# A change to a kernel

A Trainium2 kernel in raw Bass. Each change is traced through the code before it is run; then its result is given, and at the end why.

## The inputs

From the reference program:

~~~python
D_MODEL = 1024
BATCH = 1
SEQ = 1024
DEPTH = 1
DEC_BATCH = 8
DEC_SEQ = 4
PAST_LEN = 2048
PAGE_SIZE = 128
ATT_HEADS = 8
ATT_HEAD_DIM = 64
KV_HEADS = 2
ATT_GROUP = ATT_HEADS // KV_HEADS
ATT_WIDTH = ATT_HEADS * ATT_HEAD_DIM
ROPE_THETA = 500000.0
ATT_ROPE_DIMS = ATT_HEAD_DIM // 4
IDX_HEADS = 8
IDX_DIM = 64
IDX_ROPE_DIMS = IDX_DIM // 4
TOPK_MAX = 256
Q_BLOCK = 128
RET_HEADS = 4
RET_HEAD_DIM = 128
RET_WIDTH = RET_HEADS * RET_HEAD_DIM
RET_ROPE_THETA = 10000.0
RET_CHUNK = 128
MIX_WIDTH = ATT_WIDTH + RET_WIDTH
PEER_HEADS = 8
PEER_NKEYS = 128
PEER_EXPERTS = PEER_NKEYS * PEER_NKEYS
PEER_KEY_DIM = 128
PEER_HALF = PEER_KEY_DIM // 2
PEER_TOPK = 16
PEER_BLOCK = 128
NORM_EPS = 1e-6
GN_EPS = 1e-6
IN_SPLITS = (ATT_WIDTH, KV_HEADS * ATT_HEAD_DIM, KV_HEADS * ATT_HEAD_DIM,
             IDX_HEADS * IDX_DIM, IDX_DIM, IDX_HEADS,
             RET_WIDTH, RET_WIDTH, RET_WIDTH, RET_WIDTH)
IN_WIDTH = sum(IN_SPLITS)
F32 = jnp.float32
def setup_inputs(seed: int = 0) -> dict:
    key = jax.random.key(seed)
    ks = jax.random.split(key, 20)
    n_pages = PAST_LEN // PAGE_SIZE
    n_used = DEC_BATCH * n_pages
    n_phys = n_used + (n_used + 3) // 4
    perm = jax.random.permutation(ks[0], n_phys)[:n_used]
    page_table = perm.reshape(DEC_BATCH, n_pages).astype(jnp.int32)
    nrm = jax.random.normal
    return {
        'x_prompt': nrm(ks[1], (BATCH, SEQ, D_MODEL), F32),
        'x_sample': nrm(ks[2], (DEC_BATCH, DEC_SEQ, D_MODEL), F32),
        'cache_k': nrm(ks[3], (DEPTH, n_phys, PAGE_SIZE, KV_HEADS, ATT_HEAD_DIM), F32),
        'cache_v': nrm(ks[4], (DEPTH, n_phys, PAGE_SIZE, KV_HEADS, ATT_HEAD_DIM), F32),
        'cache_idx_k': nrm(ks[5], (DEPTH, n_phys, PAGE_SIZE, IDX_DIM), F32),
        'state_ret': nrm(ks[6], (DEPTH, DEC_BATCH, RET_HEADS, RET_HEAD_DIM, RET_HEAD_DIM), F32),
        'page_table': page_table,
        'norm_attn_w': 1.0 + 0.02 * nrm(ks[7], (DEPTH, D_MODEL), F32),
        'w_in': nrm(ks[8], (DEPTH, D_MODEL, IN_WIDTH), F32) * D_MODEL ** -0.5,
        'ret_gn_w': 1.0 + 0.02 * nrm(ks[9], (DEPTH, RET_WIDTH), F32),
        'w_out': nrm(ks[10], (DEPTH, MIX_WIDTH, D_MODEL), F32) * MIX_WIDTH ** -0.5,
        'norm_ffn_w': 1.0 + 0.02 * nrm(ks[11], (DEPTH, D_MODEL), F32),
        'peer_w_q': nrm(ks[12], (DEPTH, D_MODEL, PEER_HEADS * PEER_KEY_DIM), F32) * D_MODEL ** -0.5,
        'peer_sub_keys_1': nrm(ks[13], (DEPTH, PEER_NKEYS, PEER_HALF), F32) * PEER_HALF ** -0.5,
        'peer_sub_keys_2': nrm(ks[14], (DEPTH, PEER_NKEYS, PEER_HALF), F32) * PEER_HALF ** -0.5,
        'peer_u': nrm(ks[15], (DEPTH, PEER_EXPERTS, D_MODEL), F32) * D_MODEL ** -0.5,
        'peer_v': nrm(ks[16], (DEPTH, PEER_EXPERTS, D_MODEL), F32) * PEER_HEADS ** -0.5,
        'final_norm_w': 1.0 + 0.02 * nrm(ks[17], (D_MODEL,), F32),
    }
def setup_inputs(seed=0):
    import zlib
    import numpy as np
    out = dict(_drawn_inputs(seed))
    spreads = {}
    factors = {'ret_gn_w': 8.938, 'final_norm_w': 23.421, 'norm_ffn_w': 10.518, 'cache_k': 2.831}
    for name, (base, spread) in spreads.items():
        noise = np.random.default_rng([zlib.crc32(name.encode()), seed]).standard_normal(out[name].shape)
        drawn = base * np.exp(spread * noise) if base else spread * noise
        out[name] = jnp.asarray(drawn.astype(out[name].dtype))
    for name, factor in factors.items():
        out[name] = (out[name] * factor).astype(out[name].dtype)
    return out
~~~

## The kernel

This version passes the check below. Parts that the changes do not touch are left out, as marked.

~~~python
from contextlib import ExitStack
import numpy as np
import concourse.bass as bass
from concourse import mybir
F32 = mybir.dt.float32
I32 = mybir.dt.int32
U32 = mybir.dt.uint32
ALU = mybir.AluOpType
ACT = mybir.ActivationFunctionType
AX = mybir.AxisListType
P = 128
D = 1024
KC = D // P
SEQ = 1024
NB, NT = 8, 4
NS = NB * NT
PAST = 2048
PAGE = 128
TILES = SEQ // P
# ... lines 20 to 24 left out
HCS = 5
HA, HD, KVH = 8, 64, 2
HI = 8
HR, RD = 4, 128
QA, KA, VA, QI, KI, WI, QR, KR, VR, GR = 0, 512, 640, 768, 1280, 1344, 1352, 1864, 2376, 2888
INW = 3400
# ... lines 31 to 33 left out
PH, PK, NKEY, EXPERTS = 8, 16, 128, 128 * 128
SLOTS = PH * PK
CAND = PK + (PK - 1) * PK // 2
RING = 8
PAIR = 2
# ... lines 39 to 44 left out
HALF = P // 2
SL = PAST + NS
LOGG = [float(np.log1p(-(2.0 ** (-5.0 - h)))) for h in range(HR)]
def constants():
# ... lines 49 to 88 left out
    same = (tok[:, None] // NT == tok[None, :] // NT) & (tok[None, :] <= tok[:, None])
# ... lines 90 to 93 left out
    rows = np.arange(P) % NS // NT
# ... lines 95 to 98 left out
def claims(what, t, part):
# ... lines 100 to 135 left out
        names += [("sKT", b, c)] * (c < 4) + [("slog", b, c - 1)] * (c > 0)
    elif what == "smask":
        names.append(("smask",) + part)
    elif what == "sprobs":
        names.append(("spT",) + part)
    elif what == "mixT":
        names += [("mixT", t, g) for g in range(2)]
    elif what == "nT":
        names += [("nT", t, g) for g in range(2)]
    elif what == "keys":
        names.append(("keys", t, part))
    elif what == "wrow":
        names += [("wffn", t, j) for j in range(2)]
    elif what == "frow":
        names += [("wfin", t, j) for j in range(2)]
    return names
def freed_later(name):
    kind = name[0]
    if kind == "decayed":
        return ("decayed" if name[1] < TILES else "sdecayed", name[1], 0)
    if kind == "state":
        return ("carried", name[1], 0)
    if kind == "logit":
        return ("soften", name[1], name[2])
    if kind == "sstate":
        return ("sstated", TILES, name[1])
    if kind == "wiT":
        return ("swiT", name[1], 0)
    if kind == "snsum":
        return ("splace", name[1], 0)
    if kind == "smask":
# ... lines 167 to 177 left out
    for what, t, part in schedule:
        if what in ("hold", "sret"):
# ... lines 180 to 194 left out
class Step:
    def __init__(self, what, t, part, on="", cost=0.0, after=0, lag=1.2):
        self.entry = (what, t, part)
        self.on, self.cost, self.after, self.lag = on, cost, after, lag
# ... lines 199 to 202 left out
        steps = [Step("load", t, 0, "", 0, 1, 8.0)]
# ... lines 204 to 224 left out
        steps = [Step("load", t, 0, "", 0, 1, 12.0), Step("sheads", t, 0, "P", 3.0, 1, 2.5), Step("spad", t, 0, "D", 4.0, 2, 0.3),
                 Step("sdecay", t, 0, "P", 1.2, 2), Step("sdecayed", t, 0, "D", 4.5, 1, 0.3), Step("sret", t, 0, "P", 10.0, 1, 0.5)]
# ... lines 227 to 255 left out
def back_steps(t):
    n = heads_of(t)
    steps = [Step("resid", t, 0, "", 0, 0, 4.0)]
    for j in range(CHUNKS):
        if j == CHUNKS - 1:
            steps.append(Step("wrow", t, 0, "P", 2.0))
# ... lines 262 to 268 stand in the diff
    steps += [Step("cand", t, 0, "D", 1.7 * n / PH, 0, 0.3)]
    steps += [Step("best", t, i, "D", 3.5, 0, 0.3) for i in range(n // 2)]
    steps += [Step("gexp", t, 0)]
    steps += [Step("pick", t, i, "D", (1.6, 2.3, 2.3, 2.3, 2.3, 2.3, 2.3, 1.6)[i] * n / PH, 0, 0.3) for i in range(8)]
    return steps
def project_steps():
    steps, late = [], None
    for n in range(PIECES):
        for t in range(FIRST, TILES + 1):
            steps.append(Step("piece", t, n, "P", 3.5 if n != 5 else 1.7, 0, 0.7))
            if late:
                steps.append(Step("rotate", late[0], late[1], "D", 2.2 if 6 <= late[1] < ROTATED else 1.4 if late[1] < 6 else 0.0, 2, 0.3))
                if late[1] in (2, 5):
                    steps.append(Step("keep", late[0], late[1], "P", 0.4, 1, 0.6))
            late = (t, n)
    return steps + [Step("rotate", late[0], late[1], "D", 0.0, 1, 5.0)]
def units(t):
    return (SLOTS if t < TILES else SLOTS * NS // P) // PAIR
# ... lines 287 to 290 left out
        self.steps, self.at, self.ends = steps, 0, [0.0]
# ... lines 292 to 306 left out
PERIOD, LEAD, LAST, ROW, LATENCY, NEAR = 400.0, 150.0, 1.3, 2.62, 3.4, 0.4
def make_schedule():
    s = [("rows", 0, 0), ("rows", 1, 0)]
    for n in range(PIECES):
        s.append(("piece", 0, n))
        if n - 1 in (2, 5):
            s.append(("keep", 1, n - 1))
        s.append(("piece", 1, n))
        s.append(("rotate", 1, n))
        if n in (2, 5):
            s.append(("keep", 0, n))
        if n + 2 <= TILES:
            s.append(("rows", n + 2, 0))
    claimed = [name for entry in s for name in claims(*entry)]
    listed = set(s)
    clock = {"P": 0.0, "D": 0.0}
    fronts = [Stream(front_steps(t), (t - 2) * PERIOD - LEAD, PERIOD if t < TILES else LAST * PERIOD) for t in range(TILES + 1)]
    backs = [Stream(back_steps(t), (t - 1) * PERIOD, 0.9 * PERIOD) for t in range(TILES + 1)]
    front = back = 0
    project, projected = Stream(project_steps(), 1e5, PERIOD), []
# ... lines 327 to 333 stand in the diff
        n0 = SLOTS * t + PAIR * k
        if any(n >= 0 and n not in summed for n in range(n0 - 4, n0 - 4 + PAIR)):
            return None
        free = max(chosen[t], projected[0]) + LATENCY
        for n in range(SLOTS * t + PAIR * k - RING, SLOTS * t + PAIR * (k + 1) - RING):
# ... lines 339 to 345 stand in the diff
        if back <= TILES:
            yield "back", backs[back]
        if not projected:
            yield "project", project
# ... lines 350 to 352 left out
    def candidates():
        for kind, stream in heads():
# ... lines 355 to 363 left out
            if what == "load" and t:
                if t > 1 and not projected:
                    continue
                ready = max(ready, mixed[t - 1], projected[0] if t > 1 else 0.0)
            if what == "resid":
                if t not in mixed or (t and t - 1 not in seeded) or (t >= 2 and t - 2 not in finished):
# ... lines 370 to 380 stand in the diff
        t, k = pair
        if t in chosen and t not in seeded:
            yield "P", kept.get(t - 1, 0.0), -1e9, "seed"
        if t in seeded and (t, k) in weighed:
            yield "P", weighed[t, k] + 1.0, t * PERIOD + PERIOD * k / units(0), "sums"
        t = len(finished)
        if t in kept and (t + 1 in seeded or t == TILES):
            if t in rowed:
                yield "D", rowed[t], -1e8, "finish"
            elif not blocked(("frow", t, 0)):
                yield "P", kept[t] - 2.0, -1e8, "frow"
    while len(finished) <= TILES:
        choice = list(candidates())
        free = [c for c in choice if not c[0]]
        if free:
            on, start, _, kind = free[0]
        else:
            first = {o: min([max(clock[o], c[1]) for c in choice if c[0] == o], default=1e18) for o in clock}
            on = min(clock, key=first.get)
            near = [c for c in choice if c[0] == on and max(clock[on], c[1]) <= first[on] + NEAR]
            _, start, _, kind = min(near, key=lambda c: c[2])
            start = max(clock[on], start)
        if kind in ("front", "back", "project"):
            stream = project if kind == "project" else fronts[front] if kind == "front" else backs[back]
# ... lines 405 to 407 left out
            listed.add(e.entry)
            claimed += claims(*e.entry)
            if on:
                clock[on] = start + e.cost
            end = start + e.cost + e.lag
            stream.advance(end)
            if what == "keys":
# ... lines 415 to 422 stand in the diff
                front += 1
# ... lines 424 to 433 stand in the diff
            claimed += claims("frow", t, 0)
            clock["P"] = start + 2.0
            rowed[t] = clock["P"] + 0.3
        elif kind == "unit":
            t, k = dot
            s.append(("unit", t, k))
            rows_at = arrival(t, k)
            clock["D"] = start + PAIR * 1.32
            weighed[t, k] = clock["D"] + 1.2
            dot = (t, k + 1) if k + 1 < units(t) else (t + 1, 0)
        elif kind == "seed":
            s.append(("seed", pair[0], 0))
            clock["P"] = seeded[pair[0]] = start + 1.8
        elif kind == "sums":
            t, k = pair
            s.append(("sums", t, k))
            clock["P"] = start + PAIR * (1.0 if t < TILES else 1.75)
            for n in range(SLOTS * t + PAIR * k, SLOTS * t + PAIR * (k + 1)):
# ... lines 452 to 463 left out
def build(nc, x_p, x_s, cache_k, cache_v, cache_ik, state_in, pages, w_in, w_out, w_q, sk, uv,
# ... lines 465 to 481 left out
    def rows(t):
        return P if t < TILES else NS
    def x_of(t):
        return x_p[t * P:(t + 1) * P, :] if t < TILES else x_s
    with ExitStack() as ctx:
        def sb(name, shape, dt=F32):
            return ctx.enter_context(nc.sbuf_tensor(name, shape, dt))
        def sem(name):
            return ctx.enter_context(nc.semaphore(name))
        h_dram = nc.dram_tensor("h_scratch", (SEQ + NS, INW), F32, kind="Internal").ap()
        a_dram = nc.dram_tensor("a_scratch", (NB * HA * NT, HD), F32, kind="Internal").ap()
        weights = sb("weights", [P, 128 * 256])
        main = sb("main", [P, 344])
        dec = sb("dec", [P, 1024])
        keysT = sb("keysT", [P, 256])
        state = sb("state", [P, HR, RD])
        kv = sb("kv", [P, 2048 + SL])
        Hb = sb("Hb", [P, INW])
# ... lines 500 to 507 stand in the diff
        rt = sb("rt", [P, 2, P])
        colw = sb("colw", [P, 28])
        tiny = sb("tiny", [P, 64])
        nmx = sb("nmx", [P, 8])
        rs = sb("rs", [P, 8])
        rx = sb("rx", [P, TILES + 1])
        tinya = sb("tinya", [P, 4])
        tinyb = sb("tinyb", [P, 4])
        hv = sb("hv", [P, 8])
        gl = sb("gl", [P, 8])
        coef = sb("coef", [P, 8])
        xa = [weights[:, 12288 + 1024 * i:12288 + 1024 * (i + 1)] for i in range(2)]
        wch = [weights[:, 16384 + 2048 * i:16384 + 2048 * (i + 1)] for i in range(3)]
        xT = [mid[:].rearrange("p a n -> p (a n)").rearrange("p (k n) -> p k n", k=KC)]
        xT += [weights[:, 21504 + 1024 * t:21504 + 1024 * (t + 1)].rearrange("p (k n) -> p k n", k=KC) for t in range(1, TILES)]
        xT.append(weights[:, 29696:29952].rearrange("p (k n) -> p k n", k=KC))
# ... lines 524 to 528 left out
        nT = weights[:, 11264:12288].rearrange("p (k n) -> p k n", k=KC)
# ... lines 530 to 540 left out
        ident = main[:, 0:128]
# ... lines 542 to 557 left out
        S = spare[:, 2048:2048 + SL]
# ... lines 559 to 580 left out
        free = [sem(f"free{i}") for i in range(6)]
# ... lines 582 to 585 left out
        def claim(name):
            b, u = where(name)
            if u:
                nc.tensor.wait_ge(free[b], u)
            return psum[b]
        def fill(ins, name):
            ins.then_inc(full[where(name)[0]], 1)
        def filled(eng, name):
            b, u = where(name)
            eng.wait_ge(full[b], u + 1)
            return psum[b]
        def release(ins, name):
            ins.then_inc(free[where(name)[0]], 1)
        def released(eng, name):
            b, u = where(name)
            eng.wait_ge(free[b], u + 1)
        copied = released
# ... lines 603 to 630 left out
        chosen = sem("chosen")
# ... lines 632 to 634 left out
        packed = sem("packed")
        seeded = sem("seeded")
        row_in = [sem(f"row_in{i}") for i in range(RING)]
        row_used = sem("row_used")
        hval_ready = sem("hval_ready")
# ... lines 640 to 668 left out
        def _(sp):
            def store(dst, src):
                sp.dma_start(dst, src).then_inc(stored, 16)
                NSTORE[0] += 1
            def load_x(t):
# ... lines 674 to 676 left out
                sp.dma_start(xa[t % 2][0:rows(t), :], x_of(t)).then_inc(x_in[t % 2], 16)
            def load_piece(j):
# ... lines 679 to 682 left out
                sp.dma_start(wch[j % 3][:, 0:KC * w], w_in[:, KC * c0:KC * (c0 + w)]).then_inc(wch_in[j % 3], 16)
            def piece_out(t, n):
# ... lines 685 to 687 left out
                src, done = hc[k % HCS], hc_out[k % HCS]
# ... lines 689 to 692 left out
                sp.dma_start(h_dram[t * P:t * P + R, c0:c0 + w], src[0:R, 0:w]).then_inc(done, 16)
                ko, vo, io = (k_p, v_p, ik_p) if t < TILES else (k_s, v_s, ik_s)
                o0 = t * P if t < TILES else 0
                if n == 2:
                    sp.dma_start(ko[o0:o0 + R, :], src[0:R, 0:128]).then_inc(done, 16)
                    sp.dma_start(vo[o0:o0 + R, :], src[0:R, 128:256]).then_inc(done, 16)
                elif n == 5:
                    sp.dma_start(io[o0:o0 + R, :], src[0:R, 0:64]).then_inc(done, 16)
# ... lines 701 to 711 left out
            for what, t, part in schedule:
# ... lines 713 to 716 left out
                elif what == "piece":
                    if t == 0:
# ... lines 719 to 724 left out
                        if part == PIECES - 1:
# ... lines 726 to 732 left out
                            for dst, c0, w in ((k_p, KA, 128), (v_p, VA, 128), (ik_p, KI, 64)):
                                sp.dma_start(dst[0:P, :], Hb[:, c0:c0 + w]).then_inc(first_out, 16)
# ... lines 735 to 739 left out
                elif what == "load":
                    if t:
# ... lines 742 to 751 left out
                        sp.dma_start(Hb[0:R, :], h_dram[t * P:t * P + R, :]).then_inc(h_in, 16)
# ... lines 753 to 768 left out
                elif what == "sout":
                    g = part
                    sp.wait_ge(so_ready, g + 1)
                    for bb in range(4):
                        for c in range(KVH):
                            r0 = ((4 * g + bb) * HA + 4 * c) * NT
                            p0 = 32 * bb + 16 * c
                            sp.dma_start(a_dram[r0:r0 + 16, :], so[p0:p0 + 16, g, c * HD:(c + 1) * HD]).then_inc(so_out, 16)
# ... lines 777 to 779 left out
                    for b in range(NB):
                        dst = Hb[4 * b:4 * b + 4, 0:512].rearrange("p (g c d) -> p g c d", c=KVH, d=HD)
                        for c in range(KVH):
                            src = a_dram[b * 32 + 16 * c:b * 32 + 16 * (c + 1), :].rearrange("(g t) d -> t g d", t=NT)
                            sp.dma_start(dst[:, :, c, :], src).then_inc(att_in, 16)
                elif what == "resid":
                    if t:
                        sp.wait_ge(seeded, t)
                    sp.dma_start(h1[0:R, :], x_of(t)).then_inc(residual_in, 16)
# ... lines 789 to 795 left out
                        load_wout(i + 4)
                elif what == "pick" and part == 7 and t < TILES:
                    sp.wait_ge(chosen, t + 1)
                    load_wout(CHUNKS * (t + 1) + 2)
# ... lines 800 to 814 stand in the diff
            sp.wait_ge(y_out, 16 * (TILES + 1))
            sp.wait_ge(stored, 16 * NSTORE[0])
            sp.wait_ge(states_out, 16)
        @block.tensor
        def _(pe):
            def turn_rows(t, part):
                R = rows(t)
# ... lines 822 to 824 left out
                for g in range(2):
                    b = claim(("xT", t, g))
                    for k in range(4):
                        c = (4 * g + k) * P
                        mm = nc.tensor.transpose(b[:, k * R:(k + 1) * R], xa[t % 2][0:R, c:c + P], ident[0:R, 0:R])
                    fill(mm, ("xT", t, g))
            def piece(t, n):
                R = rows(t)
                j = n if t < FIRST else PIECES + n
                w = COLS[n][1]
                copied(pe, ("xT", t, 1))
                pe.wait_ge(wch_in[j % 3], 16 * (j // 3 + 1))
                b = claim(("proj", t, n))
                for k in range(KC):
                    mm = nc.tensor.matmul(b[0:R, 0:w], xT[t][:, k, 0:R], wch[j % 3][:, k * w:(k + 1) * w],
                                          start=(k == 0), stop=(k == KC - 1))
                fill(mm, ("proj", t, n))
            def keep_keys(t, n):
# ... lines 843 to 849 stand in the diff
                b = claim(("keysT", t, n))
                fill(nc.tensor.transpose(b[:, 0:R], src, ident[0:R, 0:R]), ("keysT", t, n))
            def turn(t, part):
                pe.wait_ge(h_in, 16 * (t + 1))
                name = TURNED[part]
                c0 = (QI, QA, QR, KR)[part]
                b = claim((name, t))
                for g in range(4):
                    mm = nc.tensor.transpose(b[:, g * P:(g + 1) * P], Hb[:, c0 + g * P:c0 + (g + 1) * P], ident)
                fill(mm, (name, t))
            def decay(t, part):
                copied(pe, ("qrT", t))
                copied(pe, ("krT", t))
                b = claim(("decayed", t))
                for h in range(HR):
                    mm = nc.tensor.matmul(b[:, h * P:(h + 1) * P], krT[:, h, :], qrT[:, h, :], start=True, stop=True)
                fill(mm, ("decayed", t))
# ... lines 867 to 939 left out
            def out(t, j):
# ... lines 941 to 946 left out
                for k in (k2, k2 + 1):
                    mm = nc.tensor.matmul(b[0:R, :], mixT[:, k, 0:R], wout_sb[i % 4][:, 512 * (k - k2):512 * (k - k2 + 1)],
                                          start=(k == 0), stop=(k == KC - 1))
                if j % 4 == 3:
                    fill(mm, ("out", t, n))
                else:
                    mm.then_inc(out_used, 1)
            def weight_rows(t, what, c0):
                for j in range(2):
                    b = claim((what, t, j))
                    for k in range(4):
                        col = colw[:, c0 + 4 * j + k:c0 + 4 * j + k + 1]
                        mm = nc.tensor.matmul(b[:, k * P:(k + 1) * P], col.broadcast_to((P, P)), ident, start=True, stop=True)
                    fill(mm, (what, t, j))
            def ffn_row(t, part):
                weight_rows(t, "wffn", 12)
            def final_row(t, part):
                weight_rows(t, "wfin", 20)
            def turn_norm(t, part):
                R = rows(t)
                copied(pe, ("wffn", t, 1))
                for g in range(2):
# ... lines 969 to 975 stand in the diff
                g = i // 2
                copied(pe, ("nT", t, 1))
                if t == 0 and i == 0:
                    pe.wait_ge(weights_in, 16)
                b = claim(("peerq", t, g)) if i % 2 == 0 else bank(("peerq", t, g))
                for h in (2 * i, 2 * i + 1):
                    for k in range(KC):
                        mm = nc.tensor.matmul(b[:, (h % 4) * R:(h % 4 + 1) * R], wq_sb[:, k, h * P:(h + 1) * P], nT[:, k, 0:R],
                                              start=(k == 0), stop=(k == KC - 1))
                if i % 2:
                    fill(mm, ("peerq", t, g))
            def match_keys(t, n):
                R = rows(t)
                copied(pe, ("peerq", t, 1))
                b = claim(("keys", t, n))
# ... lines 991 to 1011 left out
            def sums(t, k):
                W = HALF if t < TILES else NS
                n0 = SLOTS * t + PAIR * k
                pe.wait_ge(diag_ready, n0 + PAIR)
# ... lines 1016 to 1177 left out
        def _(dve):
# ... lines 1179 to 1210 left out
            def rotate(h, c0, n, hd, half, cos, sin, R):
# ... lines 1212 to 1221 left out
                return V.tensor_tensor(x2, x2, s1, ALU.add)
            def turn_piece(h, c, t, n):
                R, r = rows(t), rot[t]
# ... lines 1225 to 1227 left out
                    ins = rotate(h, c, KVH, HD, 8, r[:, 0:8], r[:, 8:16], R)
                    if t < TILES:
                        link(ins)
                        ins = V.tensor_copy(vall[:, t, :], h[:, c + 128:c + 256])
                    return ins
# ... lines 1233 to 1239 stand in the diff
                if t:
                    return
                if n == 0:
                    dve.wait_ge(rot_in, 32)
                if n < ROTATED:
                    copied(dve, ("proj", 0, n))
                    ins = turn_piece(Hb, COLS[n][0], 0, n)
# ... lines 1247 to 1251 left out
                elif n == PIECES - 1:
                    copied(dve, ("proj", 0, n))
                    V.memset(tiny[0:1, 39:40], 0.0).then_inc(h_in, 16)
# ... lines 1255 to 1295 left out
            def carried(t, part):
                b = filled(dve, ("state", t))
                for h in range(HR):
                    ins = V.scalar_tensor_tensor(state[:, h, :], state[:, h, :], float(np.exp(LOGG[h] * P)),
# ... lines 1300 to 1304 left out
                V.memset(tiny[0:1, 37:38], 0.0).then_inc(state_ready, 1)
            def scored(t, part):
# ... lines 1307 to 1314 left out
                else:
                    V.scalar_tensor_tensor(d, mid[:, m % 2, 0:w], wi, d, ALU.mult, ALU.add).then_inc(relu_used, 1)
# ... lines 1317 to 1335 left out
            def soften(t, h):
# ... lines 1337 to 1347 left out
                if nch == 2:
                    V.tensor_scalar(nmx[:, h:h + 1], tiny[:, 48:49], tiny[:, 49:50], -HD ** -0.5, ALU.max, ALU.mult).then_inc(logits_ready, 1)
                else:
                    V.tensor_scalar(nmx[:, h:h + 1], tiny[:, 48:49], -HD ** -0.5, None, ALU.mult).then_inc(logits_ready, 1)
                dve.wait_ge(logits_ready, 8 * t + h + 1)
            def mixed(t, part):
                dve.wait_ge(probs_ready, 8 * (t + 1))
                link(V.reciprocal(tiny[:, 50:58], rs[:, 0:8]))
                o = filled(dve, ("att", t))
                dst = Hb[:, 0:512].rearrange("p (h d) -> p h d", h=HA)
                release(V.tensor_tensor(dst, o[:, :].rearrange("p (h d) -> p h d", h=HA),
                                        tiny[:, 50:58, None].broadcast_to((P, HA, HD)), ALU.mult), ("att", t))
                released(dve, ("att", t))
                V.memset(tiny[0:1, 36:37], 0.0).then_inc(mix_ready, 1)
            def add(t, n):
                R = rows(t)
                dve.wait_ge(residual_in, 16 * (t + 1))
                b = filled(dve, ("out", t, n))
                release(V.tensor_tensor(h1[0:R, 512 * n:512 * (n + 1)], b[0:R, :], h1[0:R, 512 * n:512 * (n + 1)], ALU.add), ("out", t, n))
                released(dve, ("out", t, n))
            def norm(t, part):
# ... lines 1369 to 1380 stand in the diff
                for step in range(5):
                    for k, (vals, idxs, a) in enumerate(groups):
                        if step:
                            dve.wait_ge(dve_chain, last[k])
                        half = slice(0, 8) if step < 3 else slice(8, 16)
# ... lines 1386 to 1395 left out
            def top(t, i):
                copied(dve, ("keys", t, i // 2 if t < TILES else 0))
# ... lines 1398 to 1413 left out
            def pick_experts(t, i):
# ... lines 1415 to 1424 left out
                elif i < 7:
# ... lines 1426 to 1433 left out
                    else:
                        link(V.tensor_reduce(pick[:, a, 0:n], eq, AX.X, ALU.add))
                else:
                    g = gate[:, t % 2, 0:nh]
                    link(V.scalar_tensor_tensor(abf[:, 0, 0:n], pick[:, 0, 0:n], float(NKEY), pick[:, 1, 0:n], ALU.mult, ALU.add))
                    link(V.tensor_copy(eid[:, t % 2, 0:n], abf[:, 0, 0:n]))
                    dve.wait_ge(gate_exp, t + 1)
                    total = tiny[:, 50:50 + nh]
                    link(V.tensor_reduce(total, g, AX.X, ALU.add))
                    link(V.reciprocal(total, total))
                    V.tensor_tensor(g, g, total[:, :, None].broadcast_to((P, nh, PK)), ALU.mult).then_inc(chosen, 1)
# ... lines 1445 to 1456 stand in the diff
                dve.wait_ge(y_kept, t + 1)
                link(inverse_rms(tiny[0:R, 3:4], ykeep, R))
                for j in range(2):
                    b = filled(dve, ("wfin", t, j))
                    c = slice(512 * j, 512 * (j + 1))
                    release(V.scalar_tensor_tensor(ykeep[0:R, c], ykeep[0:R, c], tiny[0:R, 3:4], b[0:R, :], ALU.mult, ALU.mult), ("wfin", t, j))
            def spad(t, part):
# ... lines 1464 to 1466 left out
                q = Hb[0:NS, 0:512].rearrange("p (h d) -> p h d", h=HA)
# ... lines 1468 to 1470 left out
                link(V.tensor_scalar(ptf[:], ptf[:], 8.0, main[:, 276:277], ALU.mult, ALU.add))
                V.tensor_copy(gi[:], ptf[:]).then_inc(gi_ready, 1)
            def sdecayed(t, part):
                copied(dve, ("qrT", t))
# ... lines 1475 to 1484 left out
            def skd(t, k):
                if k >= 2:
                    filled(dve, ("sstate", k - 2))
                V.tensor_scalar(mid[0:NS, k % 2, :], Hb[0:NS, KR:KR + 512], s32[:, 132 + k:133 + k], None, ALU.mult).then_inc(kdm_ready, 1)
            def sstated(t, k):
                b = filled(dve, ("sstate", k))
                for h in range(HR):
                    ins = V.scalar_tensor_tensor(states[:, k, h, :], states[:, k, h, :], float(np.exp(LOGG[h] * NT)),
# ... lines 1493 to 1497 left out
                V.memset(tiny[0:1, 36:37], 0.0).then_inc(states_new, 1)
            def sstored(t, part):
                V.memset(tiny[0:1, 38:39], 0.0).then_inc(kd_ready, 1)
# ... lines 1501 to 1535 left out
            def sexp(t, g):
                released(dve, ("smask", g, 4))
                link(V.tensor_reduce(tiny[:, 48:49], tiny[:, 40:45], AX.X, ALU.max))
                V.tensor_scalar(nmx[:, g:g + 1], tiny[:, 48:49], -HD ** -0.5, None, ALU.mult).then_inc(smax_ready, 1)
            def sout(t, g):
# ... lines 1541 to 1545 left out
                V.memset(tiny[0:1, 36:37], 0.0).then_inc(so_ready, 1)
                if g == 1:
                    V.memset(tiny[0:1, 38:39], 0.0).then_inc(mix_ready, 1)
# ... lines 1549 to 1557 left out
        def _(act):
            A = nc.scalar
            def turned_rows(t, part):
                R = rows(t)
                if t == 0:
                    act.wait_ge(consts_in, 32)
                    A.activation(tinya[0:1, 0:4], main[0:1, 0:4], ACT.Copy).then_inc(act_chain, 1)
# ... lines 1565 to 1586 left out
            def keep_keys(t, n):
# ... lines 1588 to 1595 left out
                A.activation(tinya[0:1, 0:1], tinya[0:1, 1:2], ACT.Copy).then_inc(keys_kept, 1)
            def turn(t, part):
# ... lines 1598 to 1601 left out
                if part < 2:
                    dst = (qiT, qaT)[part]
                    src = b[:, :].rearrange("p (g n) -> p g n", g=4)
# ... lines 1605 to 1609 left out
            def silu(t, part):
# ... lines 1611 to 1618 left out
                A.activation(Hb[0:R, KR:KR + 512], Hb[0:R, GR:GR + 512], ACT.Silu).then_inc(silu_ready, 1)
# ... lines 1620 to 1627 left out
            def attend(t, step):
                nch = (t + 4) // 4
                if 2 <= step < HA + 2:
                    g = step - 2
                    for c in range(nch):
# ... lines 1633 to 1637 left out
                        release(A.activation(mid[:, m % 2, 0:n * P], b[:, 0:n * P], ACT.Copy), ("pT", t, g, c))
            def soften(t, h):
# ... lines 1640 to 1642 left out
                A.activation(s_h, s_h, ACT.Exp, bias=nmx[:, h:h + 1], scale=HD ** -0.5, accum_out=rs[:, h:h + 1]).then_inc(probs_ready, 1)
            def keep(t, name, dst, g):
                R = rows(t)
                b = filled(act, (name, t, g))
                src = b[:, 0:4 * R].rearrange("p (k n) -> p k n", k=4)
                release(A.activation(dst[:, 4 * g:4 * g + 4, 0:R], src, ACT.Copy), (name, t, g))
            def turn_mix(t, part):
                R = rows(t)
                keep(t, "mixT", mixT, 0)
                b = filled(act, ("mixT", t, 1))
                for k in range(4):
                    ins = A.activation(mixT[:, 4 + k, 0:R], b[:, k * R:(k + 1) * R], ACT.Copy, scale=colw[:, 8 + k:9 + k])
                release(ins, ("mixT", t, 1))
            def turn_norm(t, part):
                if t >= 2:
                    act.wait_ge(y_out, 16 * (t - 1))
                keep(t, "nT", nT, 0)
                keep(t, "nT", nT, 1)
            def peer_queries(t, i):
                if i % 2:
                    keep(t, "peerq", mixT, i // 2)
            def match_keys(t, n):
                if t:
                    act.wait_ge(chosen, t)
                b = filled(act, ("keys", t, n))
                release(A.activation(keys_sb[:, 512 * n:512 * (n + 1)], b[:, :], ACT.Copy), ("keys", t, n))
            def gate_exps(t, part):
                act.wait_ge(gate_shifted, t + 1)
                g = gate[:, t % 2, 0:heads_of(t)]
                A.activation(g, g, ACT.Exp).then_inc(gate_exp, 1)
            def unit(t, k):
                select = halves if t < TILES else fold
                W = HALF if t < TILES else NS
                gates = gate[:, t % 2].rearrange("p h k -> p (h k)")
                n0 = SLOTS * t + PAIR * k
                c = n0 % RING
                act.wait_ge(hval_ready, n0 // PAIR + 1)
                A.activation(gl[:, c:c + PAIR], hv[:, c:c + PAIR], ACT.Gelu).then_inc(gelu_ready, 1)
                act.wait_ge(gelu_ready, n0 // PAIR + 1)
# ... lines 1682 to 1685 left out
                act.wait_ge(coef_ready, n0 // PAIR + 1)
                for n in range(n0, n0 + PAIR):
                    if n >= 4:
                        act.wait_ge(row_used, n - 3)
                    A.activation(diag[:, n % 4, 0:W], select[:, 0:W], ACT.Copy, scale=coef[:, n % RING:n % RING + 1]).then_inc(diag_ready, 1)
            def ycopy(t, part):
                R = rows(t)
                act.wait_ge(row_used, SLOTS * t + PAIR * units(t))
# ... lines 1694 to 1696 left out
                A.activation(ykeep[0:R, 512:1024], yacc[0:R, 512:1024], ACT.Copy).then_inc(y_kept, 1)
            def sheads(t, part):
                b = filled(act, ("qiT", t))
                for a, first, pair in ((0, 0, 0), (0, 1, 5), (1, 1, 0), (1, 0, 4)):
                    src = b[:, NS * pair:NS * (pair + 4)].rearrange("p (h b t) -> p h b t", h=4, b=NB)
# ... lines 1702 to 1734 left out
            def sexp(t, g):
                act.wait_ge(smax_ready, g + 1)
                A.activation(S[:, 0:SL], S[:, 0:SL], ACT.Exp, bias=nmx[:, g:g + 1], scale=HD ** -0.5, accum_out=rs[:, g:g + 1]).then_inc(sexp_ready, 1)
# ... lines 1738 to 1754 left out
        def _(pool):
# ... lines 1756 to 1760 left out
            def unit(t, k):
                if k == 0:
# ... lines 1763 to 1768 left out
                    pool.wait_ge(chosen, t + 1)
                for s in range(PAIR * k, PAIR * k + PAIR):
                    n = SLOTS * t + s
                    if n >= RING:
                        pool.wait_ge(row_used, n - RING + 1)
# ... lines 1774 to 1830 left out
def kernel(x_prompt, x_sample, cache_k, cache_v, cache_idx_k, state_ret, page_table,
# ... lines 1832 to 1845 left out
    arrays = {
# ... lines 1847 to 1851 left out
        "w_in": _np.concatenate([a(w_in)[0][:, order_in][:, c:c + w].reshape(KC, P, w).transpose(1, 0, 2).reshape(P, KC * w)
                                 for c, w in COLS], axis=1), "w_out": a(w_out)[0][order_out].reshape(4, 2, P, 2, 512).transpose(3, 0, 2, 1, 4).reshape(CHUNKS, P, D), "w_q": a(peer_w_q)[0], "sk": sk,
        "uv": _np.concatenate([a(peer_u)[0], a(peer_v)[0]], axis=1),
        "cols": _np.concatenate([a(norm_attn_w).reshape(8, P).T, a(ret_gn_w).reshape(4, P).T,
# ... lines 1856 to 1862 stand in the diff
        feed[f"in_{name}"] = v
        args.append(nc.dram_tensor(f"in_{name}", v.shape, _mybir.dt.from_np(v.dtype), kind="ExternalInput").ap())
    for name, shape in _OUTS:
        args.append(nc.dram_tensor(f"out_{name}", shape, F32, kind="ExternalOutput").ap())
# ... lines 1867 to 1874 left out
~~~

## The check

Each version is built for the chip and then run in the instruction-level simulator with its race detector on. The run must end, and the outputs must be finite and agree with the reference within bounds. A version can fail by a data race, a semaphore race, a deadlock, NaN or inf, wrong values, a read of memory that it has not written, or a refusal by the build. The simulator fills memory that was never written with NaN and refuses most reads of bytes that still belong to an earlier tile.

## Change 1, to the kernel above

~~~diff
--- before.py
+++ after.py
@@ -262,7 +262,7 @@
         steps.append(Step("out", t, j, "P", 1.8, 1 if j in (0, 4) else 0, 0.4))
         if j % 4 == 3:
             steps.append(Step("add", t, j // 4, "D", 0.8, 1, 4.0 if j == 3 else 0.3))
-    steps += [Step("norm", t, 0, "D", 5.5, 0, 0.3), Step("nT", t, 0, "P", 2.6, 1, 1.8)]
+    steps += [Step("norm", t, 0, "D", 7.0, 0, 0.3), Step("pack", t, 0, "", 0, 1, 0.0), Step("nT", t, 0, "P", 3.0, 1, 1.8)]
     steps += [Step("peerq", t, i, "P", 3.8, 1 if i == 0 else 0) for i in range(4)]
     steps += [Step("keys", t, i, "P", 1.0, 1 if i == 0 else 0) for i in range(4 if t < TILES else 1)]
     steps += [Step("top", t, i, "D", 3.4, 1 if i == 0 else 0, 0.3) for i in range(n)]
@@ -327,7 +327,7 @@
     project.due = [1e5 if e.on == "P" else -1e6 for e in project.steps]
     rows_at = 0.0
     chosen, keyed, mixed, seeded, finished, kept = {}, {}, {}, {}, {}, {}
-    normed, packed, rowed = {}, {}, {}
+    rowed = {}
     weighed, summed = {}, {}
     dot, pair = (0, 0), (0, 0)
     def arrival(t, k):
@@ -339,7 +339,7 @@
             if n >= 0 and n not in summed:
                 return None
             free = max(free, summed.get(n, 0.0) + LATENCY)
-        return max(free, rows_at, packed[t] - PAIR * ROW) + PAIR * ROW
+        return max(free, rows_at) + PAIR * ROW
     def heads():
         if front <= TILES:
             yield "front", fronts[front]
@@ -370,11 +370,8 @@
                     continue
                 ready = max(ready, mixed[t], seeded.get(t - 1, 0.0))
             yield e.on, ready, stream.due[stream.at], kind
-        t = len(packed)
-        if t in normed and dot == (t, 0):
-            yield "", 0.0, 0.0, "pack"
         t, k = dot
-        if t in chosen and t in packed and projected:
+        if t in chosen and projected:
             at = arrival(t, k)
             if at is not None:
                 yield "D", at, t * PERIOD + PERIOD * k / units(0), "unit"
@@ -415,8 +412,6 @@
                 keyed[t] = end
             if what == "mixT":
                 mixed[t] = end
-            if what == "norm":
-                normed[t] = end
             if stream.head() is None and kind == "project":
                 projected.append(end)
             elif stream.head() is None and kind == "front":
@@ -424,10 +419,6 @@
             elif stream.head() is None:
                 chosen[t] = end
                 back += 1
-        elif kind == "pack":
-            t = len(packed)
-            s.append(("pack", t, 0))
-            packed[t] = max(normed[t], clock["D"]) + 4.5
         elif kind == "frow":
             t = len(rowed)
             s.append(("frow", t, 0))
@@ -500,8 +491,7 @@
         spare = sb("spare", [P, 2048 + SL])
         mid = sb("mid", [P, 2, 512])
         h1 = sb("h1", [P, D])
-        xn = sb("xn", [P, D])
-        xp = sb("xp", [P, 2, D])
+        xp = sb("xp", [P, 2, 2, D])
         eid = sb("eid", [P, 2, SLOTS], I32)
         gate = sb("gate", [P, 2, PH, PK])
         diag = sb("diag", [P, 4, HALF])
@@ -800,15 +790,13 @@
                     load_wout(CHUNKS * (t + 1) + 3)
                 elif what == "pack":
                     copied(sp, ("wffn", t, 1))
-                    if t:
-                        sp.wait_ge(hval_ready, SLOTS * t // PAIR)
                     if t < TILES:
                         for g in range(2):
-                            for q in range(2):
-                                sp.dma_start(xp[HALF * q:HALF * (q + 1), g, :], xn[HALF * g:HALF * (g + 1), :]).then_inc(packed, 16)
+                            here, there = slice(HALF * g, HALF * (g + 1)), slice(HALF * (1 - g), HALF * (2 - g))
+                            sp.dma_start(xp[there, t % 2, g, :], xp[here, t % 2, g, :]).then_inc(packed, 16)
                     else:
-                        for q in range(P // NS):
-                            sp.dma_start(xp[NS * q:NS * (q + 1), 0, :], xn[0:NS, :]).then_inc(packed, 16)
+                        for q in range(1, P // NS):
+                            sp.dma_start(xp[NS * q:NS * (q + 1), t % 2, 0, :], xp[0:NS, t % 2, 0, :]).then_inc(packed, 16)
                 elif what == "finish":
                     copied(sp, ("wfin", t, 1))
                     sp.dma_start(y_p[t * P:t * P + R, :] if t < TILES else y_s, ykeep[0:R, :]).then_inc(y_out, 16)
@@ -843,7 +831,7 @@
                 R = rows(t)
                 if t == 0:
                     pe.wait_ge(first_rotated, 1 if n == 2 else 2)
-                    src = Hb[:, KA:KA + 128] if n == 2 else xn[:, 0:128]
+                    src = Hb[:, KA:KA + 128] if n == 2 else xp[:, 1, 1, 0:128]
                 else:
                     pe.wait_ge(rotated, turned_at[(t, n)] + 1)
                     src = hc[piece_no[(t, n)] % HCS][0:R, 0:128] if n == 2 else hc[piece_no[(t, n)] % HCS][0:R, 128:256]
@@ -969,7 +957,10 @@
                     b = claim(("nT", t, g))
                     for k in range(4):
                         c = (4 * g + k) * P
-                        mm = nc.tensor.transpose(b[:, k * R:(k + 1) * R], xn[0:R, c:c + P], ident[0:R, 0:R])
+                        for h in range(2 if t < TILES else 1):
+                            r0, n = (HALF * h, HALF) if t < TILES else (0, NS)
+                            mm = nc.tensor.transpose(b[:, k * R + r0:k * R + r0 + n], xp[r0:r0 + n, t % 2, h, c:c + P],
+                                                     ident[r0:r0 + n, r0:r0 + n])
                     fill(mm, ("nT", t, g))
             def peer_queries(t, i):
                 R = rows(t)
@@ -1233,7 +1224,7 @@
                 if n == 5:
                     link(rotate(h, c, 1, HD, 8, r[:, 0:8], r[:, 8:16], R))
                     link(V.tensor_scalar(h[0:R, c + HD:c + HD + HI], h[0:R, c + HD:c + HD + HI], HI ** -0.5 * HD ** -0.5, None, ALU.mult))
-                    twice = xn[0:R, 0:128] if t == 0 else h[0:R, 128:256]
+                    twice = xp[:, 1, 1, 0:128] if t == 0 else h[0:R, 128:256]
                     return V.tensor_copy(twice.rearrange("p (a d) -> p a d", a=2), h[0:R, None, c:c + HD].broadcast_to((R, 2, HD)))
                 return rotate(h, c, 2, RD, 64, r[:, 16:80], r[:, 80:144], R)
             def first_piece(t, n):
@@ -1369,12 +1360,13 @@
                 R = rows(t)
                 inverse_rms(tiny[0:R, 2:3], h1, R).then_inc(h1_ready, 1)
                 dve.wait_ge(h1_ready, t + 1)
-                if t:
-                    dve.wait_ge(packed, 64 * t)
                 for j in range(2):
                     b = filled(dve, ("wffn", t, j))
                     c = slice(512 * j, 512 * (j + 1))
-                    release(V.scalar_tensor_tensor(xn[0:R, c], h1[0:R, c], tiny[0:R, 2:3], b[0:R, :], ALU.mult, ALU.mult), ("wffn", t, j))
+                    for g in range(2 if t < TILES else 1):
+                        p = slice(HALF * g, HALF * (g + 1)) if t < TILES else slice(0, NS)
+                        ins = V.scalar_tensor_tensor(xp[p, t % 2, g, c], h1[p, c], tiny[p, 2:3], b[p, :], ALU.mult, ALU.mult)
+                    release(ins, ("wffn", t, j))
                 released(dve, ("wffn", t, 1))
             def top16(groups):
                 last = [0] * len(groups)
@@ -1445,12 +1437,12 @@
                     dve.wait_ge(chosen, t + 1)
             def unit(t, k):
                 if k == 0:
-                    dve.wait_ge(packed, 64 * (t + 1))
+                    dve.wait_ge(packed, 32 * (t + 1) if t < TILES else 32 * t + 16 * (P // NS - 1))
                 for s in range(PAIR * k, PAIR * k + PAIR):
                     n = SLOTS * t + s
                     dve.wait_ge(row_in[n % RING], 16 * (n // RING + 1))
                     u = ring[:, n % RING, 0:D]
-                    ins = V.tensor_tensor_reduce(u, u, xp[:, s % 2 if t < TILES else 0, :], 1.0, 0.0, ALU.mult, ALU.add, hv[:, n % RING:n % RING + 1])
+                    ins = V.tensor_tensor_reduce(u, u, xp[:, t % 2, s % 2 if t < TILES else 0, :], 1.0, 0.0, ALU.mult, ALU.add, hv[:, n % RING:n % RING + 1])
                 ins.then_inc(hval_ready, 1)
             def finish(t, part):
                 R = rows(t)
@@ -1856,7 +1848,7 @@
                                   a(norm_ffn_w).reshape(8, P).T, a(final_norm_w).reshape(8, P).T], axis=1),
         "c_rope": rope, "c_main": main, "c_dec": dec, "c_s32": s32, "c_s128": s128, "c_fold": fold,
     }
-    nc = _bacc.Bacc("TRN2", target_bir_lowering=False, num_devices=1)
+    nc = _bacc.Bacc("TRN2", target_bir_lowering=False, num_devices=1, dynamic_dma_scratch_size=4096)
     feed, args = {}, []
     for name in _NAMES:
         v = _np.ascontiguousarray(arrays[name])
~~~

### Trace

1. The hunks in order.
- `back_steps`: norm cost 7.0, a new `Step("pack", t, 0, "", 0, 1, 0.0)` right after norm, nT cost 3.0.
- Scheduler: `normed` and `packed` go, along with the candidate guarded by `dot == (t, 0)`. `unit` now needs only `t in chosen and projected`.
- SBUF: `xn` [P, D] goes; `xp` becomes [P, 2, 2, D], indexed parity, group, column.
- SP pack: `hval_ready` wait removed; 2 DMAs per prompt tile (was 4), 3 for tile 8 (was 4), on `packed`.
- PE `keep_keys` and DVE `turn_piece`: scratch moves to `xp[:, 1, 1, 0:128]`.
- PE `turn_norm`: two 64-row transposes per column block.
- DVE norm: `packed` wait removed, writes by halves into `xp`.
- DVE unit: new `packed` targets, parity index.
- Builder: DMA scratch 4096.

2. Values. For prompt tiles norm writes `xp[0:64, t%2, 0]` from rows 0 to 63 and `xp[64:128, t%2, 1]` from rows 64 to 127. Pack g=0 copies partitions 0:64 to 64:128 in group 0; g=1 copies 64:128 to 0:64 in group 1. Both groups are then full, each with its own 64 tokens twice, as the old four DMAs made them. Tile 8: norm fills 0:32, and q=1,2,3 fill 32:128. The unit reads group 0 only there. Every byte read has a writer.

3. Semaphore totals. Tile 0 adds 32, tile 4 ends at 160, tile 7 at 256. Tile 8 adds 3*16=48, total 304; the wait is 32*8+16*3=304. No target is unreachable.

4. Norm operands. For g=1, `h1[p, c]`, `tiny[p, 2:3]`, `b[p, :]` and the output all start at partition 64, one quadrant, so VectorE is not given mismatched starts. The release rides on the last half, in a FIFO engine. Tile 8 uses 0:32. These are legal.

5. PE transposes. For k=1, h=1, R=128: output `b[:, 192:256]`, input `xp[64:128, t%2, 1, c:c+P]`, identity `ident[64:128, 64:128]`. Shapes are [128,64], [64,128], [64,64]; the identity block is true identity. Columns 128:192 and 192:256 are disjoint, and nothing accumulates. Does the row position matter? Halves h=0 and h=1 sit in different row tiles and write one bank with no wait between them. The Trainium skill's PSUM page says such writes must not overlap in time on a bank. That is a silicon hazard left standing; whether the simulator's detector models two writes of one in-order engine this way is not shown.

6. Old scratch use. DVE writes `xp[:, 1, 1, 0:128]` for tile 0, piece 5; PE reads it after `first_rotated` reaches 2. The next writer is norm(1), which waits `filled(dve, ("wffn", 1, j))`, produced by PE much later in its order. Norm(0) and pack(0) use parity 0. No overlap.

7. Does norm(2) overwrite parity 0 too early? `resid` of t needs `t - 2 not in finished` to be false, so the whole of tile 0's units and its finish precede norm(2) on DVE. Unit(0,0) waited for pack(0). Parity reuse is closed by that condition and by norm(2)'s own wait on `h1_ready`, whose increment comes after tile 0's units on DVE; PE's tile 0 reads were followed by `copied(pe, ("nT", 0, 1))` and chosen results.

8. What did the removed waits carry besides buffer reuse? Before, `dve.wait_ge(packed, 64 * t)` in norm(t) put pack(t-1)'s completion before norm(t), and hence before pack(t), which waits for `("wffn", t, 1)`. It also had `hval_ready`. Now SP's pack(t) has only `copied(sp, ("wffn", t, 1))`. The sole remaining reader of `packed` is unit(t,0). So a wait on `packed` puts pack(t-1)'s completion before pack(t) only if unit(t-1,0) precedes norm(t) on DVE.

9. Order for later tiles, say t=4. Resid(5) needs seeded[4]; seed(4) needs the pair at tile 4, so all units of tile 3 are listed and the dot is (4,0) or beyond. Norm(5) then needs a 4.0 lag plus eight outs of 1.8, over 18 us; unit(4,0) has the earlier due and its rows take about 9 us. Unit(4,0) comes first there in practice. No printed rule forces it, though.

10. Order for t=1. Unit(0,0) is offered only with `t in chosen and projected`. Project P steps have due 1e5, the lowest priority, and cover tiles 2 to 8. With FIRST as 2, and piece 5 being the 72-wide one, the starts in `QA...GR` and the `wch` width of 8*256 suggest 14 pieces: 7*(13*3.5+1.7) is about 330 us of P. COLS itself is left out.

11. Back(1) does not wait for projection in the printed code: `if t > 1 and not projected` exempts load(1), and resid(1) asks for mixed[1] and seeded[0] only. Seed(0) asks only for chosen[0], with due -1e9. Back(0) costs about 7+27+2+14+17 us of D; fronts 0 and 1 are short-context tiles. Norm(1), due near 0, is thus reached well before 330 us of filler pieces end. Lines 355 to 363 are left out and could add a condition, but none is printed.

12. Resulting DVE order: norm(0), back(0), norm(1), ..., unit(0,0). SP: pack(0), two DMAs, then pack(1), two DMAs, released by norm(1). No wait on `packed` stands between them. Unit(0,0) waits `packed >= 32`, and up to 64 can arrive from four DMAs. The DMA page warns that two DMAs in flight on one semaphore let the later one's engine completions fill the earlier count, and that one queue gives no completion order. So 32 could be met by pack(1)'s pair if nothing else ordered the packs. Real time makes pack(0) finish long before, so the values likely stay right; a missing ordering is what a race detector looks at.

13. Does another path prove pack(0) complete? Its destinations `xp[64:128, 0, 0]` and `xp[0:64, 0, 1]` are read only by units. PE's nT reads the norm-written halves, not the copied ones. No path exists through these reads.

14. Deadlock. Pack sits after norm in the list, and SP blocks only on an earlier entry; removing waits adds no cycle.

15. Space. `xn` frees 4096 bytes, `xp` adds 8192, so the net is +4096, against a scratch of 4096 instead of 16 KiB. The total cannot be formed, but it falls on net. A smaller descriptor ring under the Pool gathers is a secondary risk; the Trainium skill gives no count that decides it.

16. Weighing. Data placement, counts and parity hold. The fault met first is likely at unit(0,0): its `packed` wait of 32 can be satisfied by increments of pack(1) unless something else orders them, since the `packed` wait left norm. It depends on norm(1) preceding unit(0,0), which the printed guards favour strongly. The forecast is a semaphore race, with the row-tile bank hazard and the scratch size behind it.

Verdict before the run: it fails with a semaphore race (chance of passing: 35 in 100).

### Result

The version failed with a data race.

~~~text
PsumBankConflict: PSUM bank conflict (core 0): PE WRITE(bank2) and the earlier PE WRITE(bank2) both use PSUM bank 2, partitions 0-31, and nothing orders them: the earlier instruction is PE instruction #654 and engine PE is only synchronized with PE instructions through #640. PSUM collision: two Tensor Engine matmuls from different row tiles (stationary operands at SBUF partitions 0 and 64, tiling mode 64x128) write the same PSUM bank quadrant (partitions 0-127 and 0-127) without ordering. The PE array runs different row tiles of one tiling mode concurrently; on trn2 this is NRT error 1004 (PSUM_COLLISION) at 4 or more fp32 columns per matmul and silently wrong sums at 1-2 columns.
Prior Instruction I-1643 :  PE Matmult wait:S[free2]>=30 out=[dt.float32@bank2_set:[[512, 128], [1, 64]]] in=[dt.float32@main_set:[[344, 64], [1, 64]], dt.float32@xp_set:[[4096, 64], [1, 128]]] start_tensor_calc=True stop_tensor_calc=True is_transpose=True tile_size=(64, 128) tile_position=(0, 0) 
Current Instruction I-1644 :  PE Matmult out=[dt.float32@bank2_set+64:[[512, 128], [1, 64]]] in=[dt.float32@main_set+22080:[[344, 64], [1, 64]], dt.float32@xp_set+263168:[[4096, 64], [1, 128]]] start_tensor_calc=True stop_tensor_calc=True is_transpose=True tile_size=(64, 128) tile_position=(64, 0) 
~~~

## Trying a fix

Step 5 found it: I-1643 at tile_position (0, 0) and I-1644 at (64, 0) both write bank2, with PE synchronized only through #640. A PE wait must separate the halves. Step 12's unordered increments of `packed` may remain as well, if nothing else orders the packs; SP is made to wait for the previous pack.

~~~diff
--- before.py
+++ after.py
@@ -624,4 +624,5 @@
         y_kept = sem("y_kept")
         packed = sem("packed")
+        half_turned = sem("half_turned")
         seeded = sem("seeded")
         row_in = [sem(f"row_in{i}") for i in range(RING)]
@@ -791,4 +792,6 @@
                 elif what == "pack":
                     copied(sp, ("wffn", t, 1))
+                    if t:
+                        sp.wait_ge(packed, 32 * t)
                     if t < TILES:
                         for g in range(2):
@@ -956,8 +959,11 @@
                 for g in range(2):
                     b = claim(("nT", t, g))
-                    for k in range(4):
-                        c = (4 * g + k) * P
-                        for h in range(2 if t < TILES else 1):
-                            r0, n = (HALF * h, HALF) if t < TILES else (0, NS)
+                    for h in range(2 if t < TILES else 1):
+                        r0, n = (HALF * h, HALF) if t < TILES else (0, NS)
+                        if h:
+                            mm.then_inc(half_turned, 1)
+                            pe.wait_ge(half_turned, 2 * t + g + 1)
+                        for k in range(4):
+                            c = (4 * g + k) * P
                             mm = nc.tensor.transpose(b[:, k * R + r0:k * R + r0 + n], xp[r0:r0 + n, t % 2, h, c:c + P],
                                                      ident[r0:r0 + n, r0:r0 + n])
~~~

The four transposes of row tile 0 complete before row tile 64 writes that bank; the count 2 * t + g + 1 rises once per group. SP's wait of 32 * t puts each pack's increments after those counted by the previous unit's wait, reaching 256 before tile 8. The extra semaphore and the self-waits should cause no deadlock. The 4096-byte DMA scratch under the gathers remains the main risk, since the first fault stopped the run early. Chance of passing: 77 in 100.

The patched version passed the check.

The run confirms that waiting on `half_turned` clears the bank conflict; the patched version was not run on a chip. The patch cures the fault. "A PE wait must separate the halves" is too strong: halves written to different banks would not collide either. The need for the SP wait is unproven: "unordered increments" rests on an order that step 10 draws from a guessed piece count in left-out `COLS`. It keeps successive packs from overlapping; a `packed` wait in norm, as before, would serve too.

## Why change 1 failed

The deciding rule is in the message and on the PSUM page of the Trainium skill: different row tiles may not write one bank quadrant at once, even at disjoint columns, and software has to order them. PE program order does not. The earlier kernel was protected by reading `xn[0:R, c:c + P]`: each transpose started at partition 0, so all of them used the same row tile.

The trace in hindsight. Step 5 found the exact pair and the rule, then set it aside with "whether the simulator's detector models two writes of one in-order engine this way is not shown". Step 16 ranked it behind a semaphore race and wrongly put the fault met first at unit(0,0). The pair is certain for every prompt tile, since the two transposes of a column block are adjacent on PE with nothing between them. It also precedes `unit(0, 0)`, which needs tile 0 chosen.

The race of steps 12 and 16 rests on norm(1) preceding unit(0,0), which steps 10 and 11 support with a guessed piece count and with left-out lines unread. No run reported that semaphore race: the first stopped at the bank conflict, and the patched version orders the packs by its SP wait. The patched version keeps the scratch size of step 15, and the check accepted it.

To carry over. When PE matmuls or transposes of one tiling mode take operands from different row tiles, such as partitions 0 and 64, check that they do not write the same PSUM bank quadrant unordered; disjoint columns and PE program order do not separate row tiles.
